# A change to a kernel

A Trainium2 kernel in raw Bass. Each change is traced through the code before it is run; then its result is given, and at the end why.

## The inputs

From the reference program:

~~~python
D_MODEL = 1024
BATCH = 1
SEQ = 512
DEPTH = 1
HEAD_DIM = 64
A_GROUPS = ((128, 1), (512, 4), (2048, 16))
A_HEADS = 4
B_Q_HEADS = 8
B_KV_HEADS = 2
B_GROUP = B_Q_HEADS // B_KV_HEADS
B_WINDOW = 128
C_HEADS = 4
X_HEADS = 4
MEM_LEN = 256
D_FF = -(-8 * D_MODEL // (3 * 256)) * 256
NUM_BUCKETS = 32
MAX_DISTANCE = 2048
BLOCK = 128
N_A_BIAS = len(A_GROUPS) * A_HEADS
N_BIAS_HEADS = N_A_BIAS + B_Q_HEADS
FGATE_BIAS = 3.0
NEG_INF = -1e30
LN_EPS = 1e-5
ALPHA = (2 * DEPTH) ** 0.25
BETA = (8 * DEPTH) ** -0.25
IN_SPLITS = (
    len(A_GROUPS) * A_HEADS * HEAD_DIM,
    len(A_GROUPS) * A_HEADS * HEAD_DIM,
    len(A_GROUPS) * A_HEADS * HEAD_DIM,
    B_Q_HEADS * HEAD_DIM,
    B_KV_HEADS * HEAD_DIM,
    B_KV_HEADS * HEAD_DIM,
    C_HEADS * HEAD_DIM,
    C_HEADS * HEAD_DIM,
    C_HEADS * HEAD_DIM,
    C_HEADS,
    3 * D_MODEL,
)
IN_WIDTH = sum(IN_SPLITS)
SPLIT_POINTS = [int(p) for p in np.cumsum(IN_SPLITS)[:-1]]
~~~

The reference program's inputs, by name, type and shape:

~~~text
x: float32 [1, 512, 1024]
mem: float32 [1, 256, 1024]
w_in: float32 [1, 1024, 6916]
b_in: float32 [1, 6916]
attn_sinks: float32 [1, 8]
w_branch_a: float32 [1, 256, 1024]
w_branch_b: float32 [1, 512, 1024]
w_branch_c: float32 [1, 256, 1024]
w_mix_out: float32 [1, 1024, 1024]
ln1_g: float32 [1, 1024]
ln1_b: float32 [1, 1024]
w_xq: float32 [1, 1024, 256]
w_xkv: float32 [1, 1024, 512]
w_xo: float32 [1, 256, 1024]
ln2_g: float32 [1, 1024]
ln2_b: float32 [1, 1024]
w_ffn_in: float32 [1, 1024, 5632]
w_ffn_out: float32 [1, 2816, 1024]
ln3_g: float32 [1, 1024]
ln3_b: float32 [1, 1024]
rel_bias: float32 [32, 20]
~~~

## The kernel

This version passes the check below. Parts that the changes do not touch are left out, as marked.

~~~python
from contextlib import ExitStack
import numpy as np
import concourse.bass as bass
from concourse import mybir
from concourse.alu_op_type import AluOpType as ALU
F32 = mybir.dt.float32
F32R = mybir.dt.float32r
BF16 = mybir.dt.bfloat16
ACT = mybir.ActivationFunctionType
P = 128
D = 1024
SEQ = 512
MEM = 256
DH = 64
KT = D // P
TT = SEQ // P
N_AH, N_G = 4, 3
N_BH, N_BKV, N_CH, N_XH = 8, 2, 4, 4
D_FF = 2816
# ... lines 20 to 29 left out
GATES = 3844
# ... lines 31 to 75 left out
PF = 79
PO = PF + 2 * (D_FF // P)
P_END = PO + D_FF // P
N_PAIR = D // 256
FF_T = D_FF // P
FF_PAIR = FF_T // 2
FRONT = ([("piece", 18), ("scores", 0), ("piece", 19), ("scores", 1), ("piece", 20), ("scores", 2), ("piece", 21),
          ("scores", 3), ("piece", 22), ("piece", 23), ("piece", 24), ("forward", 0), ("piece", 25), ("piece", 26),
          ("piece", 27), ("back", 0), ("piece", 28), ("piece", 29), ("turns", 0), ("piece", 30)])
# ... lines 85 to 91 stand in the diff
N_TAIL = 6
def products_in_order():
    order = []
    for n in range(N_BLOCK):
# ... lines 96 to 101 left out
        order += [("P6", n), ("P2", n), ("P7", n)]
    return order + [("P4", N_BLOCK - 1), ("P3", N_BLOCK - 1)]
PRODUCT = {key: m for m, key in enumerate(products_in_order())}
LAST = N_BLOCK - 1
def counted(p):
    return p if p < PO else p - 2 * N_BLOCK
# ... lines 108 to 124 left out
def make_jobs():
    jobs = []
    for h in range(N_AH):
        base, pair, part = 2048 * h, h - h % 2, h % 2
        even, odd = head_units(pair), head_units(pair + 1)
# ... lines 130 to 132 left out
        for at, kind, b0, first in ((1, "A1", 896, True), (3, "A2", 1408, False)):
# ... lines 134 to 147 left out
        pair, at = h - h % 2, [2048 * h + a for a in C_AT]
# ... lines 149 to 187 left out
def build_layer(nc, A, out):
# ... lines 189 to 238 left out
    w_f1 = A["w_ffn_in"][0].rearrange("(k p) n -> p k n", p=P)
# ... lines 240 to 243 left out
    with ExitStack() as ctx:
        def sem(name):
            return ctx.enter_context(nc.semaphore(name))
        def sb(name, shape, dt=F32, stack=None):
            return (stack or ctx).enter_context(nc.sbuf_tensor(name, shape, dt))
        sb("pad_base", [P, 96])
        raw = [sb(f"raw{i}", [P, 2048]) for i in range(2)]
        w_hi = [sb(f"w_hi{i}", [P, 1024], F32R) for i in range(2)]
        w_lo = [sb(f"w_lo{i}", [P, 1024], F32R) for i in range(2)]
        xt_hi = sb("xt_hi", [P, KT, SEQ], F32R)
        xt_lo = sb("xt_lo", [P, KT, SEQ], F32R)
# ... lines 255 to 297 left out
        sa = sb("sa", [P, 2, 512])
        ht = sb("ht", [P, 512])
# ... lines 300 to 334 left out
        with ExitStack() as keep:
# ... lines 336 to 345 left out
            with ExitStack() as st:
# ... lines 347 to 349 left out
                with ExitStack() as st2:
                    o_hi = sb("o_hi", [P, KT, SEQ], F32R, st2)
                    sb("pad_v", [P, PAD_V], F32, st2)
                    o_lo = sb("o_lo", [P, KT, SEQ], F32R, st2)
                    m_hi = sb("m_hi", [P, KT, SEQ], F32R, st2)
                    m_lo = sb("m_lo", [P, KT, SEQ], F32R, st2)
                with ExitStack() as st2:
                    x_hi = sb("x_hi", [P, 4, 1024], F32R, st2)
                    sb("pad_x", [P, PAD_V], F32, st2)
                    x_lo = sb("x_lo", [P, 4, 1024], F32R, st2)
# ... lines 360 to 364 left out
                xr = sb("xr", [P, SEQ], F32, st)
                xm = sb("xm", [P, SEQ], F32, st)
                sb("pad_c", [P, 2 * KT * SEQ + PAD_V - N_XH // 2 * MEM - 2 * N_XH * DH - 6 * 1024 - 3 * SEQ], F32, st)
                qx = sb("qx", [P, 2, SEQ], F32, st)
                probx = sb("probx", [P, 2, 2048], F32, st)
                ptx = sb("ptx", [P, PT_SLOTS, 512], F32, st)
                ox_hi = sb("ox_hi", [P, 2, SEQ], F32R, st)
                ox_lo = sb("ox_lo", [P, 2, SEQ], F32R, st)
# ... lines 373 to 380 stand in the diff
        raw_in = [sem(f"raw_in{i}") for i in range(2)]
        first_in = sem("first_in")
        first_hi, first_lo = sem("first_hi"), sem("first_lo")
        hi_done, lo_done, piece_done = sem("hi_done"), sem("lo_done"), sem("piece_done")
# ... lines 385 to 388 left out
        turned, turn_hi, turn_lo = sem("turned"), sem("turn_hi"), sem("turn_lo")
# ... lines 390 to 408 left out
        merge_step, ffn_step = sem("merge_step"), sem("ffn_step")
# ... lines 410 to 412 left out
            sem("rows_done"), sem("y_done"), sem("mean_done"), sem("sq_done"), sem("rstd_done"), sem("norm_done"), sem("gb_in"))
        memkv_out, xq_ps, xq_out, zero_ready = sem("memkv_out"), sem("xq_ps"), sem("xq_out"), sem("zero_ready")
# ... lines 415 to 423 stand in the diff
            sem("seed_done"), sem("u2_done"), sem("u3_done"), sem("c22_done"), sem("c12_done"))
        silu0_done, silu1_done = sem("silu0_done"), sem("silu1_done")
        m0_done, m1_done, hh_done = sem("m0_done"), sem("m1_done"), sem("hh_done")
# ... lines 427 to 471 left out
        def split_slot(p):
# ... lines 473 to 477 left out
            if PF + 2 <= p < PF + 4:
                return c_hi[:, PF + 3 - p, :], c_lo[:, PF + 3 - p, :]
            if p == PO:
                return s1_hi[:, :], s1_lo[:, :]
            if PO + FF_T - N_TAIL <= p < PO + FF_T - 2:
                i = 2 * (p - (PO + FF_T - N_TAIL))
                return (x[:, i:i + 2, :].rearrange("p k c -> p (k c)") for x in (xt_hi, xt_lo))
            return w_hi[p % 2][:, :], w_lo[p % 2][:, :]
        def quarter(x):
            return x[:, :].rearrange("p (k c) -> p k c", k=4)
        def x_sum(j, part):
            if j == 4:
                return (xt_hi, xt_lo)[part][:, 0:4, 256:512]
            return quarter(((s1_hi, s1_lo), (s2_hi, s2_lo), (s3_hi, s3_lo))[j - 1][part])
        def left_operand(kind, part):
            x = (xt_hi, xt_lo)[part]
            if kind == "P1":
                return x[:, 0:4, 0:256]
            if kind == "P2":
                return x[:, 4:8, 0:256]
# ... lines 498 to 504 stand in the diff
        def right_operand(kind, n):
            if kind == "P1":
                return w_quarter(n, 0, 0)
            if kind == "P2":
# ... lines 509 to 511 left out
            if kind == "P5":
                return w_t1[:, :, :]
            if kind == "P7":
# ... lines 515 to 521 stand in the diff
        def bank_b(n):
            return ps[:, 5 + 2 * (n % 2), 0:256]
        def bank_c(n):
            return ps[:, 2 + n % 2, 256:512]
        def held(n):
            return u_a if n % 2 == 0 else ht
        LO, HI = slice(0, 256), slice(256, 512)
        def slot_spent(p):
# ... lines 530 to 541 left out
            if PF <= p < PF + 2:
                return p - 3
            if PF + 2 <= p < PF + 4:
# ... lines 545 to 550 left out
        def raw_piece(p):
            hi, lo = split_slot(p)
            i, slot = piece_place(p)
# ... lines 554 to 573 left out
        def chunk_loads(c):
# ... lines 575 to 582 left out
            if p < PVBC:
                n0 = 256 * (c - 3)
# ... lines 585 to 590 left out
            if c < 13:
                n0 = QB + 256 * (c - 11)
# ... lines 593 to 595 left out
            if c < 16:
                n0 = QC + 256 * (c - 14)
# ... lines 598 to 608 left out
        CG, CM, CF, CO = 16, 32, 40, 40 + 2 * FF_PAIR
# ... lines 610 to 616 left out
        F_IN = [arrive_at[CF - 2], arrive_at[CF - 1]]
        block = ctx.enter_context(nc.Block())
        @block.sync
        def _(sp):
            first_chunk = raw[0][:, :].rearrange("p (k c) -> p k c", k=KT)
            for n, (t, hf) in enumerate(X_TURNS):
                if t < 2:
                    cols = slice(512 * hf, 512 * hf + 512)
                    sp.dma_start(x_nat[:, t, cols], A["x"][0, t * P:(t + 1) * P, cols]).then_inc(x_in[t, hf], 16)
                elif hf == 0:
                    sp.dma_start(x_nat[:, t, :], A["x"][0, t * P:(t + 1) * P, :]).then_inc(x_in[t, hf], 16)
                if n == 0:
                    sp.dma_start(first_chunk[:, 0:4, :], chunk_loads(0)[0][1][:, 0:4, :]).then_inc(first_in, 16)
            sp.dma_start(first_chunk[:, 4:8, :], chunk_loads(0)[0][1][:, 4:8, :]).then_inc(raw_in[0], 16)
            def load(c):
                if c >= 2:
                    sp.wait_ge(lo_done, last_piece(c - 2) + 1)
                for dst, src in chunk_loads(c):
                    sp.dma_start(dst, src).then_inc(raw_in[c % 2], 16)
            load(1)
            for i in range(3):
                rows = slice(N_BUCKETS * i, N_BUCKETS * i + N_BUCKETS)
                sp.dma_start(one_hot[rows, :], A["one_hot"]).then_inc(table_src, 16)
                sp.dma_start(rel[rows, :], A["rel_bias"]).then_inc(table_src, 16)
            for dst, src in ((b_rows[0:30, :], A["b_in"][0:1, 0:30 * P].rearrange("a (n p) -> (a n) p", p=P)),
# ... lines 642 to 647 left out
                sp.dma_start(dst, src).then_inc(small_in, 16)
            def tables(tab, rows, h0, nh, width, cols):
                for a in range(0, P, ROW_COPIES):
                    src = bass.AP(rows, h0 * ROW_COPIES * width + P - 1 - a,
                                  [[width - 1, ROW_COPIES], [ROW_COPIES * width, nh], [1, cols]])
                    sp.dma_start(tab[a:a + ROW_COPIES, h0:h0 + nh, :], src).then_inc(table_in, 16)
            for c in range(2, CG):
                load(c)
                if c == TAB_A_AFTER:
                    sp.wait_ge(seg_out, 16 * 4)
                    sp.wait_ge(mem_turned, 4)
# ... lines 659 to 663 left out
                if c == 3:
                    sp.dma_start(mem_nat[:, :, :], A["mem"][0].rearrange("(m p) n -> p m n", p=P)).then_inc(mem_in, 16)
            for i in range(N_PAIR):
                for q in range(4):
                    sp.wait_ge(lo_done, i * 8 + (PG + 2 * q - 2))
                    k8 = raw[q % 2][:, :].rearrange("p (k c) -> p k c", k=KT)
                    if q < 3:
                        n0 = GATES + q * D + i * 256
                        sp.dma_start(k8, w_in[:, :, n0:n0 + 256]).then_inc(raw_in[q % 2], 16)
                    else:
                        for w, (k0, k1) in zip(w_br, ((0, 2), (2, 6), (6, 8))):
                            sp.dma_start(k8[:, k0:k1, :], w[:, :, i * 256:(i + 1) * 256]).then_inc(raw_in[1], 16)
            for c in range(CM, CF):
                load(c)
                if c == CM:
                    sp.wait_ge(o_ab_lo, N_OUT_AB)
                    sp.wait_ge(o_lo_done, KT - N_OUT_AB)
                    sp.dma_start(resid[:, :, :], A["x"][0].rearrange("(t p) n -> p t n", p=P)).then_inc(resid_in, 16)
                    for i, w in enumerate(("ln1_g", "ln1_b")):
                        sp.dma_start(gb[:, i, :], A[w][0:1, :].to_broadcast([P, D])).then_inc(gb_in, 16)
# ... lines 684 to 701 stand in the diff
                if n < 2:
                    sp.wait_ge(op_lo, PRODUCT["P3", LAST - 1 + n] + 1)
                else:
                    sp.wait_ge(lo_done, counted(PO + 2 * n - 2))
                sp.dma_start(raw[n % 2][:, :].rearrange("p (k c) -> p k c", k=2),
                             w_f2[:, 2 * n:2 * n + 2, :]).then_inc(raw_in[n % 2], 16)
                if n == 1:
                    sp.wait_ge(prod_done, PRODUCT["P6", LAST] + 1)
                    for i, w in enumerate(("ln3_g", "ln3_b")):
                        sp.dma_start(gb[:, i, :], A[w][0:1, :].to_broadcast([P, D])).then_inc(gb_in, 16)
            for t in range(TT - 1):
                sp.wait_ge(norm_done, 2 * TT + t + 1)
                sp.dma_start(out[0, t * P:(t + 1) * P, :], resid[:, t, :]).then_inc(stored, 16)
            for c in range(2):
                sp.wait_ge(norm_done, 3 * TT + c)
                cols = slice(512 * c, 512 * c + 512)
                sp.dma_start(out[0, (TT - 1) * P:, cols], resid[:, TT - 1, cols]).then_inc(stored, 16)
            sp.wait_ge(stored, 16 * (TT + 1))
        @block.gpsimd
        def _(pool):
# ... lines 722 to 748 left out
            for i in range(2):
                pool.tensor_copy(rel_part[:, i, :], left).then_inc(pool_step, 1)
                pool.wait_ge(pool_step, steps + 2 + 2 * i)
                pool.tensor_tensor(rel_left[:, i, :], left, rel_part[:, i, :], ALU.subtract).then_inc(pool_step, 1)
# ... lines 753 to 784 left out
            for m in range(N_OUT_AB):
# ... lines 786 to 791 left out
                pool.tensor_tensor(o_lo[:, m, :], qk[:, OUT_TILES[m], :], o_hi[:, m, :].bitcast(F32),
                                   ALU.subtract).then_inc(o_ab_lo, 1)
            def widen_cross(pair):
                c = stat_col("X", 2 * pair, 0)
                pool.wait_ge(rsum_ready, N_OUT - N_AH + pair + 1)
                if pair:
                    pool.wait_ge(recip_ps, N_OUT - N_AH + 1)
# ... lines 799 to 818 stand in the diff
                t = n % TT
                if n == TT:
# ... lines 821 to 827 stand in the diff
                pool.tensor_tensor(rstd[:, t:t + 1], var[:, t:t + 1], half[:, 0:1], ALU.pow).then_inc(rstd_done, 1)
        @block.scalar
        def _(act):
            def split(p):
                c = chunk_of(p)
                act.wait_ge(raw_in[c % 2], arrive_at[c])
                if p == PO:
                    act.wait_ge(prod_done, PRODUCT["P5", LAST] + 1)
                elif PO < p < PO + 3 or PO + FF_T - N_TAIL <= p < PO + FF_T - 2:
                    act.wait_ge(prod_done, PRODUCT["P7", LAST] + 1 if p == PO + 1 else len(PRODUCT))
                elif p >= 2:
                    act.wait_ge(piece_done, counted(slot_spent(p)) if p < PO else counted(slot_spent(p) + 2) - 2)
                src, hi, _ = raw_piece(p)
                act.copy(hi, src).then_inc(hi_done, 1)
            def turn_drain(n, count):
                t, hf = n // 2, n % 2
                act.wait_ge(turned, count + 1)
                act.copy(xt_hi[:, 4 * hf:4 * hf + 4, t * P:(t + 1) * P],
                         ps[:, 2 * t + hf, :].rearrange("p (k c) -> p k c", k=4)).then_inc(turn_hi, 1)
            def first_split(q):
                act.wait_ge(first_in, 16)
                cols = slice(512 * q, 512 * q + 512)
                act.copy(w_hi[0][:, cols], raw[0][:, cols]).then_inc((first_hi, hi_done)[q], 1)
            def x_drain(n):
                t, hf = X_TURNS[n]
                act.wait_ge(turned, n + 1)
                act.copy(xt_hi[:, 4 * hf:4 * hf + 4, t * P:(t + 1) * P],
# ... lines 855 to 871 left out
            def pt_drain(n):
                if pt_count(n)[0] is pt_act:
# ... lines 874 to 878 left out
                    act.copy(turned_probs(n)[:, 0:w], ps[:, turn_bank(n), 0:w]).then_inc(pt_act, 1)
            def first_part(k):
                act.wait_ge(av_done, acc_end[2 * k] + 1)
                half_ = acc_half("A0", k)
                act.copy(qk[half_, k // 2, :], ps[half_, acc_bank(2 * k), :]).then_inc(acc_act, 1)
            def recip_copy(k):
                act.wait_ge(recip_ps, k - N_AH + 1)
                act.wait_ge(acc_dve, k - 1)
                act.copy(qk[:, T_RECIP + k % 2, :], ps[:, recip_bank(k), :]).then_inc(recip_out, 1)
            def cross_recip(pair):
# ... lines 889 to 891 left out
                act.copy(xr[:, :], ps[:, X_RECIP[pair], :]).then_inc(recip_out, 1)
            def cross_hi(u):
                cols = slice(256 * (u % 2), 256 * (u % 2) + 256)
                act.wait_ge(xm_done, u + 1)
                act.copy(ox_hi[:, u // 2, cols], xm[:, cols]).then_inc(ox_hi_done, 1)
# ... lines 897 to 956 left out
            def gate_iteration(i, last, first=False):
                for q in range(8):
# ... lines 959 to 964 left out
                    if q < 6:
                        br, b = q // 2, q % 2
                        act.wait_ge(piece_done, i * 8 + (p + 1))
                        act.activation(sg[:, q, :], ps[:, q, :], ACT.Sigmoid,
                                       bias=bias_t[:, bass.ds(i * 2 + (30 + 8 * br + b), 1)]).then_inc(sig_done, 1)
            def gate_split(i, q, wrap):
                p = PG + q
                c = q // 2
                slot = c % 2
                base = arrive_at[CG - 2 + slot]
                within = {0: 16, 1: 16, 2: 32, 3: 64}[c]
                act.wait_ge(raw_in[slot], (i + wrap) * G_ARR[slot] + (base + within))
                act.wait_ge(piece_done, (i + wrap) * 8 + (p - 1))
                v = raw[slot][:, :].rearrange("p (k c) -> p k c", k=KT)[:, :, (q % 2) * P:(q % 2 + 1) * P]
                act.copy(w_hi[p % 2][:, :].rearrange("p (k c) -> p k c", k=KT), v).then_inc(hi_done, 1)
# ... lines 980 to 1017 left out
            split(PF)
# ... lines 1019 to 1021 left out
            split(PF + 1)
# ... lines 1023 to 1031 left out
            split(PF + 2)
            split(PF + 3)
            square(TT + 2)
# ... lines 1035 to 1050 stand in the diff
                    return
                m = PRODUCT[kind, n]
# ... lines 1053 to 1084 stand in the diff
                act.activation(sa[:, 0, HI], bank_c(n), ACT.Silu).then_inc(silu0_done, 1)
            def silu_second(n):
# ... lines 1087 to 1102 stand in the diff
                    hold_u3(n - 1)
                    op_round("P3", n - 1)
# ... lines 1105 to 1132 stand in the diff
                    sum_round(4)
            split(PO)
            hold_u3(LAST)
# ... lines 1136 to 1138 left out
            round_second(LAST // 2)
# ... lines 1140 to 1144 left out
        def _(dve):
# ... lines 1146 to 1150 left out
            def f32(ap):
                return ap.bitcast(F32)
            def rest_of(p):
                dve.wait_ge(hi_done, counted(p) + 1)
                src, hi, lo = raw_piece(p)
                dve.tensor_tensor(lo, src, f32(hi), ALU.subtract).then_inc(lo_done, 1)
            def turn_drain(n, count):
# ... lines 1158 to 1160 left out
                dve.tensor_tensor(xt_lo[at], ps[:, 2 * t + hf, :].rearrange("p (k c) -> p k c", k=4),
                                  f32(xt_hi[at]), ALU.subtract).then_inc(turn_lo, 1)
            def first_rest(q):
                dve.wait_ge((first_hi, hi_done)[q], 1)
                cols = slice(512 * q, 512 * q + 512)
                dve.tensor_tensor(w_lo[0][:, cols], raw[0][:, cols], f32(w_hi[0][:, cols]),
                                  ALU.subtract).then_inc((first_lo, lo_done)[q], 1)
            def x_drain(n):
# ... lines 1169 to 1171 left out
                dve.tensor_tensor(xt_lo[at], ps[:, X_BANK[n], :].rearrange("p (k c) -> p k c", k=4),
                                  f32(xt_hi[at]), ALU.subtract).then_inc(turn_lo, 1)
# ... lines 1174 to 1181 left out
            def drain_piece(p):
                if p == PV0 + 1:
                    dve.wait_ge(piece_done, p + 1)
                    for b in range(2):
                        dve.tensor_tensor(va[:, 2 * b:2 * b + 2, 0:256], ps[:, b, :].rearrange("p (t c) -> p t c", t=2),
                                          bv[:, 0:256].unsqueeze(1).broadcast_to([P, 2, 256]), ALU.add).then_inc(proj_out, 1)
                elif p == PV12 + 3:
                    dve.wait_ge(piece_done, p + 1)
                    for t in range(TT):
                        dve.tensor_tensor(va[:, t, 256:768], ps[:, 2 + t, :], bv[:, 256:768], ALU.add).then_inc(proj_out, 1)
                elif PQA <= p < PVBC:
                    n = p - PQA
                    dve.wait_ge(piece_done, p + 1)
                    bank = (6, 7, 0, 1)[n % 4]
                    if n < 6:
# ... lines 1197 to 1200 left out
                        dve.tensor_scalar(dst, src, bias_t[:, n:n + 1], SCALE, ALU.add, ALU.mult).then_inc(proj_out, 1)
                    else:
# ... lines 1203 to 1205 left out
                        dve.tensor_scalar(dst, src, bias_t[:, n:n + 1], None, ALU.add).then_inc(proj_out, 1)
                elif p == PVBC + 3:
                    dve.wait_ge(piece_done, p + 1)
# ... lines 1209 to 1422 left out
            def gate_rest(i, q, wrap):
                p = PG + q
                slot = (q // 2) % 2
# ... lines 1426 to 1523 left out
            def memory_key_out(n):
                dve.wait_ge(piece_done, PKX + n + 1)
                dve.tensor_copy(kx[:, n, :], ps[:, n, 0:MEM]).then_inc(memkv_out, 1)
            def query_out(half_t, n):
                if half_t == 0:
                    dve.wait_ge(xq_ps, n + 1)
                else:
                    dve.wait_ge(piece_done, PXQ + n + 1)
# ... lines 1532 to 1569 left out
            dve.wait_ge(piece_done, PVX + 2)
# ... lines 1571 to 1576 left out
            rest_of(PF)
# ... lines 1578 to 1581 left out
            rest_of(PF + 1)
# ... lines 1583 to 1594 left out
            rest_of(PF + 2)
# ... lines 1596 to 1599 left out
            rest_of(PF + 3)
            norm_gamma(TT + 3)
# ... lines 1602 to 1617 stand in the diff
            def op_rest(kind, n):
                if n > LAST:
                    return
                m = PRODUCT[kind, n]
                dve.wait_ge(op_hi, m + 1)
# ... lines 1623 to 1629 stand in the diff
            def weight_t4(n):
                dve.wait_ge(op_lo, PRODUCT["P6", n] + 1)
                dve.tensor_tensor(w_t2[:, :, :], w_quarter(n, 1, 0), w_t2[:, :, :], ALU.subtract).then_inc(t4_done, 1)
            def add_c22(n):
                dve.wait_ge(u3_done, n + 1)
                dve.tensor_tensor(held(n)[:, HI], bank_b(n), held(n)[:, HI], ALU.add).then_inc(c22_done, 1)
            def add_c12(n):
                dve.wait_ge(prod_done, PRODUCT["P3", n] + 1)
                dve.wait_ge(u2_done, n + 1)
                dve.tensor_tensor(held(n)[:, LO], bank_b(n), held(n)[:, LO], ALU.add).then_inc(c12_done, 1)
            def times_left(j):
                dve.wait_ge(prod_done, PRODUCT["P2", 2 * j + 1] + 1)
                dve.wait_ge(silu0_done, 2 * j + 1)
                dve.tensor_tensor(sa[:, 0, LO], bank_a(1), sa[:, 0, LO], ALU.mult).then_inc(m0_done, 1)
            def times_right(j):
                dve.wait_ge(prod_done, PRODUCT["P4", 2 * j + 1] + 1)
                dve.wait_ge(silu0_done, 2 * j + 2)
                dve.tensor_tensor(sa[:, 0, HI], bank_c(1), sa[:, 0, HI], ALU.mult).then_inc(m0_done, 1)
            def times_second(j):
                dve.wait_ge(c22_done, 2 * j + 2)
                dve.wait_ge(c12_done, 2 * j + 2)
# ... lines 1651 to 1658 stand in the diff
                odd, j = n % 2, n // 2 - 1
                if n:
                    add_c22(n - 1)
                    op_rest("P3", n - 1)
                weight_t2(n)
# ... lines 1664 to 1673 stand in the diff
                op_rest("P1", n + 1)
                if not odd and n:
                    hidden_rest(j, 0)
                    times_second(j)
                op_rest("P4", n)
# ... lines 1679 to 1704 stand in the diff
            op_rest("P3", LAST)
            times_right(LAST // 2)
# ... lines 1707 to 1721 left out
        def _(pe):
            def mm3(dst, a_hi, a_lo, b_hi, b_lo, start, stop):
                pe.matmul(dst, a_hi, b_hi, start=start, stop=False)
                pe.matmul(dst, a_lo, b_hi, start=False, stop=False)
                return pe.matmul(dst, a_hi, b_lo, start=False, stop=stop)
            def tile_piece(p, bank, a_hi=xt_hi, a_lo=xt_lo, cols=slice(0, SEQ), at=0, signal=True, ks=range(KT)):
                wh, wl = (w.rearrange("p (k c) -> p k c", k=KT) for w in split_slot(p))
                n = cols.stop - cols.start
                for k in ks:
                    ins = mm3(ps[:, bank, at:at + n], wh[:, k, :], wl[:, k, :], a_hi[:, k, cols], a_lo[:, k, cols],
                              k == 0, k == KT - 1)
                if signal:
                    ins.then_inc(piece_done, 1)
# ... lines 1735 to 1739 left out
            def v_piece(p, k0, nk, cols, place, pick, x_hi=xt_hi, x_lo=xt_lo, tiles=TT):
                s = p % 2
                wh, wl = (w[s][:, 0:nk * cols].rearrange("p (k c) -> p k c", k=nk) for w in (w_hi, w_lo))
# ... lines 1743 to 1748 left out
                ins.then_inc(piece_done, 1)
# ... lines 1750 to 1756 left out
            def turn_x(n):
                t, hf = X_TURNS[n]
                pe.wait_ge(x_in[(t, hf) if t < 2 else (t, 0)], 16)
                if n >= 6:
                    pe.wait_ge(turn_lo, n - 6 + 1)
# ... lines 1762 to 1765 left out
            def values(p, t):
                pe.wait_ge(turn_lo, X_TURNS.index((t, p)) + 1)
# ... lines 1768 to 1778 left out
            for q in range(2):
                pe.wait_ge((first_hi, hi_done)[q], 1)
# ... lines 1781 to 2001 left out
            def gate_iteration(i, first=False):
# ... lines 2003 to 2015 left out
                for b in range(2):
# ... lines 2017 to 2023 left out
                    wh, wl = (w[p % 2][:, :].rearrange("p (k c) -> p k c", k=KT) for w in (w_hi, w_lo))
# ... lines 2025 to 2171 left out
            for q in range(2):
                pe.wait_ge(lo_done, PF + q + 1)
                pe.wait_ge(turn_lo, 4 * TT + q + 1)
# ... lines 2175 to 2178 left out
            pe.wait_ge(turn_lo, 4 * TT + 4)
            for q in range(2):
                by_part(q, xt_lo, range(KT), 0)
            for q in range(2, 4):
                pe.wait_ge(lo_done, PF + q + 1)
# ... lines 2184 to 2189 left out
            pe.wait_ge(turn_lo, 4 * TT + 8)
            by_part(0, xt_lo, range(KT), 256).then_inc(piece_done, 1)
            for q in range(1, 4):
                tile_piece(PF + q, q, cols=slice(256, 512), at=256)
            def product(kind, n):
                m = PRODUCT[kind, n]
                pe.wait_ge(op_lo, m + 1)
                if n == 0 and kind in ("P5", "P6", "P7", "P3"):
                    pe.wait_ge(sum_lo, {"P5": 1, "P6": 2, "P7": 3, "P3": 4}[kind])
# ... lines 2199 to 2207 left out
                elif kind == "P7":
# ... lines 2209 to 2215 left out
                dst = (bank_a if kind in ("P1", "P2") else bank_b if kind in ("P5", "P3") else bank_c)(n)
                clear = kind in ("P1", "P5")
                for k in range(4):
                    pe.matmul(dst, w_h[:, k, :], x_h[:, k, :], start=clear and k == 0, stop=False, skip_group_check=True)
# ... lines 2220 to 2225 stand in the diff
                    product("P4", n - 1)
                product("P5", n)
# ... lines 2228 to 2230 left out
                product("P2", n)
                product("P7", n)
            product("P4", LAST)
            product("P3", LAST)
            for k in range(FF_T - N_TAIL):
                pe.wait_ge(lo_done, counted(PO + k) + 1)
                pe.wait_ge(h_done, k + 1)
                for t in OUT_ORDER:
# ... lines 2239 to 2246 left out
                    for n in range(2):
                        ins = rows_part(PO + k, k, t, n, h_hi, h_lo, k == 0, False)
                ins.then_inc(piece_done, 1)
            for t in range(TT):
                rows_tail(PO, FF_T, N_TAIL, t, h_hi, h_lo, lambda k: pe.wait_ge(h_done, k + 1))
def v_piece_two(pe, p, w_hi, w_lo, x_hi, x_lo, ps, k0, tiles, place, mm3, pick, part=range(4)):
    wh, wl = (w[p % 2][:, :].rearrange("p (k c) -> p k c", k=4) for w in (w_hi, w_lo))
# ... lines 2254 to 2278 left out
~~~

## The check

Each version is built for the chip and then run in the instruction-level simulator with its race detector on. The run must end, and the outputs must be finite and agree with the reference within bounds. A version can fail by a data race, a semaphore race, a deadlock, NaN or inf, wrong values, a read of memory that it has not written, or a refusal by the build. The simulator fills memory that was never written with NaN and refuses most reads of bytes that still belong to an earlier tile. The race detector takes semaphore waits and drains, with what follows from them, as order. Queue order serves between TensorE's matmuls and transposes, except in the row-tile case below; on another engine it does not order a compute instruction's write after an earlier compute instruction's read, whatever the distance. It also counts as data races, when nothing orders them, two engines on one PSUM bank and 32-partition quadrant, reads included; two matmuls from different row tiles of one tiling mode into one bank and quadrant; and two Pool instructions in which different Q7 cores both read or both write the same 16 partitions, the cores being counted from each operand's start partition. A wait on an engine's compute instruction covers its earlier compute instructions. Most reads of SBUF or PSUM bytes last written under another tensor's name are refused, padding included.

## Change 1, to the kernel above

~~~diff
--- before.py
+++ after.py
@@ -85,7 +85,9 @@
 AMID_SCORES = 24
 GATE_AHEAD = 2
 OUT_ORDER = [0, 2, 1, 3]
-N_BLOCK = 2 * (D_FF // P // 2 - 1)
+N_WHOLE = 2
+H_WHOLE = 2 * N_WHOLE
+N_BLOCK = 2 * (D_FF // P // 2 - N_WHOLE)
 X_TURNS = [(0, 0), (1, 0), (0, 1), (1, 1), (2, 0), (2, 1), (3, 0), (3, 1)]
 X_BANK = (2, 3, 4, 5, 6, 7, 2, 3)
 BY_HALVES = (TT, TT + 1)
@@ -373,8 +375,8 @@
             with ExitStack() as st:
                 h_hi = sb("h_hi", [P, FF_T, SEQ], F32R, st)
                 with ExitStack() as st2:
-                    sb("hold_h", [P, 6 * SEQ], F32, st2)
-                    sums = sb("sums", [P, 8, 4, 256], F32, st2)
+                    sb("hold_h", [P, 8 * SEQ], F32, st2)
+                    sums = sb("sums", [P, 7, 4, 256], F32, st2)
                 h_lo = sb("h_lo", [P, FF_T, SEQ], F32R, st)
                 s3_hi = sb("s3_hi", [P, D], F32R, st)
         ps = ctx.enter_context(nc.psum_tensor("ps", [P, 8, 512], F32))
@@ -415,9 +417,7 @@
         xm_done, ox_hi_done, oxl_done = sem("xm_done"), sem("ox_hi_done"), sem("oxl_done")
         silu_done, h_done = sem("silu_done"), sem("h_done")
         half_in = [sem(f"half_in{i}") for i in range(2)]
-        left_sum, sum_done, sum3_done, sum_hi, sum_lo = (
-            sem("left_sum"), sem("sum_done"), sem("sum3_done"), sem("sum_hi"), sem("sum_lo"))
-        right_sum = sem("right_sum")
+        x_kept, x_whole, sum_done, sum_hi, sum_lo = sem("x_kept"), sem("x_whole"), sem("sum_done"), sem("sum_hi"), sem("sum_lo")
         t1_done, t2_done, t3_done, t4_done = sem("t1_done"), sem("t2_done"), sem("t3_done"), sem("t4_done")
         op_hi, op_lo, prod_done = sem("op_hi"), sem("op_lo"), sem("prod_done")
         seed_done, u2_done, u3_done, c22_done, c12_done = (
@@ -498,7 +498,7 @@
             if kind == "P4":
                 return x[:, 4:8, 256:512]
             return x_sum({"P5": 1, "P6": 2, "P7": 3, "P3": 4}[kind], part)
-        F11, F12, F21, F22, SUM1, SUM2, SUM3, SUM4 = (sums[:, i, :, :] for i in range(8))
+        F11, F12, F21, SUM1, SUM2, SUM3, SUM4 = (sums[:, i, :, :] for i in range(7))
         def w_quarter(n, row, col):
             k8 = raw[n % 2][:, :].rearrange("p (k c) -> p k c", k=KT)
             return k8[:, 4 * row:4 * row + 4, P * col:P * col + P]
@@ -515,7 +515,7 @@
                 return w_quarter(n, 0, 1)
             return w_t2[:, :, :]
         def op_slot(m, part):
-            w = (w_hi, w_lo)[part][m % 4 // 2]
+            w = (w_hi, w_lo)[part][(m + 2) % 4 // 2]
             return quarter(w[:, 512 * (m % 2):512 * (m % 2) + 512])
         def bank_a(n):
             return ps[:, 4 + 2 * (n % 2), 0:256]
@@ -684,18 +684,20 @@
             sp.wait_ge(norm_done, TT)
             for i, w in enumerate(("ln2_g", "ln2_b")):
                 sp.dma_start(gb[:, i, :], A[w][0:1, :].to_broadcast([P, D])).then_inc(gb_in, 16)
-            for q in range(2):
-                sp.wait_ge(lo_done, PF + 2 * q - 2)
-                sp.dma_start(raw[q][:, :].rearrange("p (k c) -> p k c", k=KT),
-                             w_f1[:, :, q * D_FF:q * D_FF + 256]).then_inc(raw_in[q], 16)
+            for i in range(N_WHOLE):
+                for q in range(2):
+                    sp.wait_ge(lo_done, i * 4 + (PF + 2 * q - 2))
+                    n0 = i * 256 + q * D_FF
+                    sp.dma_start(raw[q][:, :].rearrange("p (k c) -> p k c", k=KT),
+                                 w_f1[:, :, n0:n0 + 256]).then_inc(raw_in[q], 16)
             for n in range(N_BLOCK):
                 q = n % 2
                 if n < 2:
-                    sp.wait_ge(lo_done, PF + 2 * q + 2)
+                    sp.wait_ge(lo_done, 4 * N_WHOLE + PF + 2 * q - 2)
                 else:
                     sp.wait_ge(op_lo, PRODUCT["P3", n - 2] + 1)
                 k8 = raw[q][:, :].rearrange("p (k c) -> p k c", k=KT)
-                n0 = (1 + n // 2) * 256 + q * D_FF
+                n0 = (N_WHOLE + n // 2) * 256 + q * D_FF
                 sp.dma_start(k8[:, 0:4, :], w_f1[:, 0:4, n0:n0 + 256]).then_inc(half_in[q], 16)
                 sp.dma_start(k8[:, 4:8, :], w_f1[:, 4:8, n0:n0 + 256]).then_inc(raw_in[q], 16)
             for n in range(FF_PAIR):
@@ -799,20 +801,13 @@
                 by_head = rsum[:, c:c + 2 * TT].rearrange("p (h t) -> p t h", t=TT)
                 pool.tensor_copy(xw[:, :, :].rearrange("p t (h d) -> p t h d", h=2),
                                  by_head.unsqueeze(3).to_broadcast([P, TT, 2, DH])).then_inc(recip_wide, 1)
-            def left_sums():
-                pool.wait_ge(turn_lo, 4 * TT + 4)
-                pool.tensor_tensor(F11, xt_hi[:, 0:4, LO].bitcast(F32), xt_lo[:, 0:4, LO].bitcast(F32), ALU.add).then_inc(left_sum, 1)
-                pool.tensor_tensor(F12, xt_hi[:, 4:8, LO].bitcast(F32), xt_lo[:, 4:8, LO].bitcast(F32), ALU.add).then_inc(left_sum, 1)
-                pool.wait_ge(left_sum, 1)
-                pool.wait_ge(right_sum, 1)
-                pool.tensor_tensor(SUM3, F11, F21, ALU.subtract).then_inc(sum3_done, 1)
             def weight_sums(n):
                 pool.wait_ge(half_in[n % 2], 16 * (1 + n // 2))
                 if n:
                     pool.wait_ge(t2_done, n)
                     pool.wait_ge(op_lo, PRODUCT["P5", n - 1] + 1)
                 pool.tensor_tensor(w_t1[:, :, :], w_quarter(n, 0, 1), w_quarter(n, 0, 0), ALU.subtract).then_inc(t1_done, 1)
-                pool.wait_ge(raw_in[n % 2], F_IN[n % 2] + 16 * (2 + n // 2))
+                pool.wait_ge(raw_in[n % 2], F_IN[n % 2] + 16 * (N_WHOLE + 1 + n // 2))
                 pool.wait_ge(t1_done, n + 1)
                 pool.tensor_tensor(w_quarter(n, 0, 1), w_quarter(n, 1, 1), w_quarter(n, 0, 1), ALU.subtract).then_inc(t3_done, 1)
             for n in range(3 * TT):
@@ -821,7 +816,6 @@
                     widen_cross(0)
                     widen_cross(1)
                 if n == 2 * TT:
-                    left_sums()
                     for b in range(N_BLOCK):
                         weight_sums(b)
                 pool.wait_ge(var_done, n + 1)
@@ -1035,16 +1029,26 @@
             square(TT + 3)
             turn_tile(2, 2)
             turn_tile(2, 3)
-            def first_silu(q):
-                act.wait_ge(piece_done, PF + q + 1)
+            def ffn_split(i, q):
+                p = PF + q
+                slot = q // 2
+                act.wait_ge(raw_in[slot], F_IN[slot] + 16 * (i + 1))
+                act.wait_ge(piece_done, 4 * i + p - 1)
+                v = raw[slot][:, :].rearrange("p (k c) -> p k c", k=KT)[:, :, (q % 2) * P:(q % 2 + 1) * P]
+                act.copy(w_hi[p % 2][:, :].rearrange("p (k c) -> p k c", k=KT), v).then_inc(hi_done, 1)
+            def first_silu(i, q):
+                act.wait_ge(piece_done, 4 * i + PF + q + 1)
+                if i:
+                    act.wait_ge(h_done, 2 * i)
                 act.activation(sa[:, q, :], ps[:, q, :], ACT.Silu).then_inc(silu_done, 1)
+            def keep_x(t):
+                at = slice(P * (t - 2), P * (t - 2) + P)
+                act.wait_ge(turn_lo, 4 * TT + 2 * t + 1)
+                act.copy(F21[:, :, at], ps[:, 2 * t, :].rearrange("p (k c) -> p k c", k=4)).then_inc(x_kept, 1)
             def sum_round(j):
-                if j == 3:
-                    act.wait_ge(sum3_done, 1)
-                else:
-                    act.wait_ge(sum_done, min(j, 3))
+                act.wait_ge(sum_done, j + 1)
                 if j == 4:
-                    act.wait_ge(piece_done, PF + 4)
+                    act.wait_ge(piece_done, PF + 4 * N_WHOLE)
                 act.copy(x_sum(j, 0), (SUM1, SUM2, SUM3, SUM4)[j - 1]).then_inc(sum_hi, 1)
             def op_round(kind, n):
                 if n > LAST:
@@ -1053,32 +1057,32 @@
                 if kind == "P1":
                     act.wait_ge(half_in[n % 2], 16 * (1 + n // 2))
                 elif kind in ("P2", "P3"):
-                    act.wait_ge(raw_in[n % 2], F_IN[n % 2] + 16 * (2 + n // 2))
+                    act.wait_ge(raw_in[n % 2], F_IN[n % 2] + 16 * (N_WHOLE + 1 + n // 2))
                 else:
                     act.wait_ge({"P5": t1_done, "P6": t2_done, "P7": t3_done, "P4": t4_done}[kind], n + 1)
                 if m >= 4:
                     act.wait_ge(prod_done, m - 3)
                 else:
-                    act.wait_ge(piece_done, PF + 2)
+                    act.wait_ge(piece_done, PF + 4 * N_WHOLE - (m < 2))
                 act.copy(op_slot(m, 0), right_operand(kind, n)).then_inc(op_hi, 1)
             def seed(n):
                 act.wait_ge(prod_done, PRODUCT["P1", n] + 1)
                 if n < 2:
-                    act.wait_ge(h_done, n + 1)
+                    act.wait_ge(h_done, H_WHOLE - 1 + n)
                 elif n % 2:
                     act.wait_ge(m0_done, 2 * (n // 2))
                 act.copy(bank_c(n), bank_a(n)).then_inc(seed_done, 1)
             def hold_u2(n):
                 act.wait_ge(prod_done, PRODUCT["P6", n] + 1)
                 if n % 2:
-                    act.wait_ge(h_done, 2 * (n // 2) + 2)
+                    act.wait_ge(h_done, H_WHOLE + 2 * (n // 2))
                 act.copy(held(n)[:, LO], bank_c(n)).then_inc(u2_done, 1)
             def hold_u3(n):
                 act.wait_ge(prod_done, PRODUCT["P7", n] + 1)
                 act.copy(held(n)[:, HI], bank_c(n)).then_inc(u3_done, 1)
             def silu_left(n):
                 act.wait_ge(prod_done, PRODUCT["P2", n] + 1)
-                act.wait_ge(h_done, n + 1)
+                act.wait_ge(h_done, H_WHOLE + n - 1)
                 act.activation(sa[:, 0, LO], bank_a(n), ACT.Silu).then_inc(silu0_done, 1)
             def silu_right(n):
                 act.wait_ge(prod_done, PRODUCT["P4", n] + 1)
@@ -1087,16 +1091,16 @@
                 act.wait_ge(c22_done, n + 1)
                 act.wait_ge(c12_done, n + 1)
                 if n == 0:
-                    act.wait_ge(h_done, 2)
+                    act.wait_ge(h_done, H_WHOLE)
                 else:
                     act.wait_ge(m1_done, n // 2)
                 act.activation(sa[:, 1, :], u_a[:, :], ACT.Silu).then_inc(silu1_done, 1)
             def round_first(j):
                 act.wait_ge(m0_done, 2 * j + 2)
-                act.copy(h_hi[:, 2 * j + 2, :], sa[:, 0, :]).then_inc(hh_done, 1)
+                act.copy(h_hi[:, H_WHOLE + 2 * j, :], sa[:, 0, :]).then_inc(hh_done, 1)
             def round_second(j):
                 act.wait_ge(m1_done, j + 1)
-                act.copy(h_hi[:, 2 * j + 3, :], ht[:, :]).then_inc(hh_done, 1)
+                act.copy(h_hi[:, H_WHOLE + 2 * j + 1, :], ht[:, :]).then_inc(hh_done, 1)
             def ffn_block(n):
                 odd, j = n % 2, n // 2 - 1
                 if n:
@@ -1105,28 +1109,35 @@
                 seed(n)
                 op_round("P6", n)
                 if odd:
+                    silu_left(n - 1)
                     silu_right(n - 1)
                 op_round("P2", n)
                 op_round("P7", n)
+                if odd and n > 1:
+                    round_second(j)
                 if not odd and n:
                     round_first(j)
                 hold_u2(n)
                 op_round("P1", n + 1)
                 if odd:
                     silu_second(n - 1)
-                else:
-                    silu_left(n)
                 op_round("P4", n)
                 op_round("P5", n + 1)
-                if not odd and n:
-                    round_second(j)
-            first_silu(0)
+            keep_x(2)
+            keep_x(3)
+            first_silu(0, 0)
+            first_silu(0, 1)
+            ffn_split(1, 0)
             sum_round(1)
-            first_silu(1)
+            ffn_split(1, 1)
+            first_silu(1, 0)
             sum_round(2)
+            ffn_split(1, 2)
+            first_silu(1, 1)
+            sum_round(3)
+            ffn_split(1, 3)
             op_round("P1", 0)
             op_round("P5", 0)
-            sum_round(3)
             for n in range(N_BLOCK):
                 ffn_block(n)
                 if n == 0:
@@ -1602,16 +1613,29 @@
             norm_end(TT + 3)
             turn_tile(2, 2)
             turn_tile(2, 3)
-            def first_hidden(b):
-                dve.wait_ge(piece_done, PF + b + 3)
-                dve.wait_ge(silu_done, b + 1)
-                if b:
-                    dve.wait_ge(h_done, 1)
+            def ffn_rest(i, q):
+                p = PF + q
+                slot, w = q // 2, p % 2
+                dve.wait_ge(hi_done, 4 * i + p + 1)
+                v = raw[slot][:, :].rearrange("p (k c) -> p k c", k=KT)[:, :, (q % 2) * P:(q % 2 + 1) * P]
+                dve.tensor_tensor(w_lo[w][:, :].rearrange("p (k c) -> p k c", k=KT), v,
+                                  f32(w_hi[w][:, :]).rearrange("p (k c) -> p k c", k=KT), ALU.subtract).then_inc(lo_done, 1)
+            def first_hidden(i, b):
+                f = 2 * i + b
+                dve.wait_ge(piece_done, 4 * i + PF + b + 3)
+                dve.wait_ge(silu_done, f + 1)
+                if f:
+                    dve.wait_ge(h_done, f)
                 dve.tensor_tensor(ht[:, :], ps[:, 2 + b, :], sa[:, b, :], ALU.mult).then_inc(ffn_step, 1)
-                dve.wait_ge(ffn_step, 2 * b + 1)
-                dve.tensor_copy(h_hi[:, b, :], ht[:, :]).then_inc(ffn_step, 1)
-                dve.wait_ge(ffn_step, 2 * b + 2)
-                dve.tensor_tensor(h_lo[:, b, :], ht[:, :], f32(h_hi[:, b, :]), ALU.subtract).then_inc(h_done, 1)
+                dve.wait_ge(ffn_step, 2 * f + 1)
+                dve.tensor_copy(h_hi[:, f, :], ht[:, :]).then_inc(ffn_step, 1)
+                dve.wait_ge(ffn_step, 2 * f + 2)
+                dve.tensor_tensor(h_lo[:, f, :], ht[:, :], f32(h_hi[:, f, :]), ALU.subtract).then_inc(h_done, 1)
+            def first_sum(t):
+                at = slice(P * (t - 2), P * (t - 2) + P)
+                dve.wait_ge(x_kept, t - 1)
+                dve.tensor_tensor(SUM1[:, :, at], ps[:, 2 * t + 1, :].rearrange("p (k c) -> p k c", k=4), F21[:, :, at],
+                                  ALU.add).then_inc(sum_done, 1)
             def sum_rest(j):
                 dve.wait_ge(sum_hi, j)
                 dve.tensor_tensor(x_sum(j, 1), (SUM1, SUM2, SUM3, SUM4)[j - 1], f32(x_sum(j, 0)), ALU.subtract).then_inc(sum_lo, 1)
@@ -1623,7 +1647,7 @@
                 dve.tensor_tensor(op_slot(m, 1), right_operand(kind, n), f32(op_slot(m, 0)), ALU.subtract).then_inc(op_lo, 1)
             def weight_t2(n):
                 dve.wait_ge(t1_done, n + 1)
-                dve.wait_ge(raw_in[n % 2], F_IN[n % 2] + 16 * (2 + n // 2))
+                dve.wait_ge(raw_in[n % 2], F_IN[n % 2] + 16 * (N_WHOLE + 1 + n // 2))
                 if n:
                     dve.wait_ge(op_lo, PRODUCT["P4", n - 1] + 1)
                 dve.tensor_tensor(w_t2[:, :, :], w_quarter(n, 1, 1), w_t1[:, :, :], ALU.subtract).then_inc(t2_done, 1)
@@ -1651,8 +1675,8 @@
                 dve.wait_ge(silu1_done, j + 1)
                 dve.tensor_tensor(ht[:, :], ht[:, :], sa[:, 1, :], ALU.mult).then_inc(m1_done, 1)
             def hidden_rest(j, second):
-                f = 2 * j + 2 + second
-                dve.wait_ge(hh_done, f - 1)
+                f = H_WHOLE + 2 * j + second
+                dve.wait_ge(hh_done, 2 * j + second + 1)
                 dve.tensor_tensor(h_lo[:, f, :], ht[:, :] if second else sa[:, 0, :], f32(h_hi[:, f, :]),
                                   ALU.subtract).then_inc(h_done, 1)
             def ffn_block(n):
@@ -1664,10 +1688,10 @@
                 op_rest("P6", n)
                 if not odd and n:
                     times_right(j)
+                op_rest("P2", n)
+                op_rest("P7", n)
                 if odd and n > 1:
                     hidden_rest(j, 1)
-                op_rest("P2", n)
-                op_rest("P7", n)
                 weight_t4(n)
                 if n:
                     add_c12(n - 1)
@@ -1679,26 +1703,33 @@
                 op_rest("P5", n + 1)
                 if odd:
                     times_left(n // 2)
-            dve.wait_ge(turn_lo, 4 * TT + 8)
-            dve.tensor_tensor(F21, f32(xt_hi[:, 0:4, HI]), f32(xt_lo[:, 0:4, HI]), ALU.add).then_inc(right_sum, 1)
-            dve.tensor_tensor(F22, f32(xt_hi[:, 4:8, HI]), f32(xt_lo[:, 4:8, HI]), ALU.add).then_inc(right_sum, 1)
-            dve.wait_ge(right_sum, 2)
-            dve.tensor_tensor(SUM1, F21, F22, ALU.add).then_inc(sum_done, 1)
-            dve.wait_ge(left_sum, 2)
-            dve.wait_ge(sum_done, 1)
+            dve.wait_ge(turn_lo, 4 * TT + 4)
+            dve.tensor_tensor(F11, f32(xt_hi[:, 0:4, LO]), f32(xt_lo[:, 0:4, LO]), ALU.add).then_inc(x_whole, 1)
+            dve.tensor_tensor(F12, f32(xt_hi[:, 4:8, LO]), f32(xt_lo[:, 4:8, LO]), ALU.add).then_inc(x_whole, 1)
+            first_sum(2)
+            first_sum(3)
+            dve.wait_ge(sum_done, 2)
+            dve.wait_ge(x_whole, 2)
             dve.tensor_tensor(SUM2, SUM1, F11, ALU.subtract).then_inc(sum_done, 1)
-            dve.wait_ge(sum_done, 2)
+            dve.tensor_tensor(SUM3, F11, F21, ALU.subtract).then_inc(sum_done, 1)
+            dve.wait_ge(sum_done, 4)
             dve.tensor_tensor(SUM4, F12, SUM2, ALU.subtract).then_inc(sum_done, 1)
+            first_hidden(0, 0)
+            ffn_rest(1, 0)
+            first_hidden(0, 1)
             sum_rest(1)
-            first_hidden(0)
+            ffn_rest(1, 1)
+            sum_rest(2)
+            ffn_rest(1, 2)
+            first_hidden(1, 0)
+            ffn_rest(1, 3)
+            sum_rest(3)
             op_rest("P1", 0)
             op_rest("P5", 0)
-            sum_rest(2)
             for n in range(N_BLOCK):
                 ffn_block(n)
                 if n == 0:
-                    first_hidden(1)
-                    sum_rest(3)
+                    first_hidden(1, 1)
                     sum_rest(4)
             rest_of(PO)
             add_c22(LAST)
@@ -2220,6 +2251,16 @@
                     pe.matmul(dst, w_l[:, k, :], x_h[:, k, :], start=False, stop=False, skip_group_check=True)
                     ins = pe.matmul(dst, w_h[:, k, :], x_l[:, k, :], start=False, stop=k == 3, skip_group_check=True)
                 ins.then_inc(prod_done, 1)
+            for q in range(4):
+                if q == 0:
+                    pe.wait_ge(silu_done, 2)
+                if q == 2:
+                    pe.wait_ge(h_done, 2)
+                pe.wait_ge(lo_done, 4 + PF + q + 1)
+                wh, wl = (w[(PF + q) % 2][:, :].rearrange("p (k c) -> p k c", k=KT) for w in (w_hi, w_lo))
+                for k in range(KT):
+                    ins = mm3(ps[:, q, :], wh[:, k, :], wl[:, k, :], xt_hi[:, k, :], xt_lo[:, k, :], k == 0, k == KT - 1)
+                ins.then_inc(piece_done, 1)
             for n in range(N_BLOCK):
                 product("P1", n)
                 if n:
~~~

### Trace

1. The hunks, in order.
- Constants: `N_WHOLE=2`, `H_WHOLE=4`, `N_BLOCK` 20→18, `LAST`=17.
- `hold_h` 6→8 tiles, `sums` 8→7 planes.
- Semaphores: `x_kept`, `x_whole` replace four.
- `F22` dropped.
- `op_slot` shifted by two.
- SP: a second whole pair loaded into `raw`; waits on `lo_done`.
- Pool: `left_sums` removed; `raw_in` offset.
- ACT: `ffn_split`, `keep_x` (banks 4, 6), rescaled waits, `silu_left` and `round_second` moved.
- DVE: `ffn_rest`, `first_sum` (banks 5, 7), all sums, `hidden_rest` moved.
- PE: four new pieces into banks 0-3.

2. Counts. PF=79, PO=123. `counted(PO)` = 123−36 = 87 = PF+8, and eight pieces now precede it. Each `raw_in[q]` receives 2+9 = 11 loads, against 1+10 before, so later arrival values stand. `ffn_split(1,q)` waits `F_IN+32`; block n waits `F_IN+16*(3+n//2)`. Both match the load order.

3. Is `raw` reloaded while read? Load i=1 waits `lo_done` 81 and 83, the rests of pieces 79-80 and 81-82. Blocks 0 and 1 wait 85 and 87, after `ffn_rest(1,1)` and `ffn_rest(1,3)`. Each rest waits `hi_done` 4+p+1 (84 for q=0, the first copy after `split(PF+3)`), so ACT's read is covered too.

4. Weight slots. Pieces (1,0)..(1,3) use w[1], w[0], w[1], w[0]. `ffn_split` waits `piece_done` 82, 83, 84, 85. At 84 piece (1,0) has left w[1]; at 85 piece (1,1) has left w[0]. `op_slot` m=0,1 gives w[1], waiting 87−1 = 86, the end of (1,2). m=2,3 gives w[0], waiting 87. At the far end there are 126 products: m=122,123 (P2, P7 of LAST) give 124%4//2 = 0, w[0]; `split(PO+1)`, p=124, writes w[0] after `P7, LAST`. m=124,125 give w[1]; p=125 waits `len(PRODUCT)`. The shift restores the parity.

5. Aliasing of `sums` with `h_lo`. 8 + 7×2 = 22 tiles, the same size. `F11` sits on tiles 8-9. `h_lo[:, 8]` is first written by `hidden_rest(2,0)` in block 6. The last read of `sums` is `sum_rest(4)`; PE's `P3, 0` waits `sum_lo` 4, and `prod_done` → ACT → `hh_done` carries the order. Tiles 0-7 overlap only `hold_h`. What occupied those bytes in the previous phase is partly in lines left out.

6. New PSUM reads. `turn_drain` uses bank `2*t+hf`, so tile 2 holds banks 4, 5 and tile 3 banks 6, 7. `keep_x(2)` waits `turn_lo` 21, `keep_x(3)` waits 23: DVE's reads of banks 4 and 6, given two counts per tile from 16 (`turn_tile` is left out). `first_sum` reads banks 5 and 7, whose ACT drains are followed by `keep_x` or by `turn_hi`; `x_kept` t−1 orders `F21`. One PSUM input per DVE instruction, fp32 outputs in SBUF: legal. Can PE overwrite these banks early? `product("P1",0)` (bank 4) and `P5, 0` (bank 5) wait `op_lo`, incremented on DVE after `first_sum`, and itself after `op_hi`, incremented on ACT after `keep_x`. By the check's rule a wait on an engine's compute instruction covers its earlier compute instructions, which closes it.

7. Sums. `sum_done`: 1, 2 from `first_sum`, 3 `SUM2`, 4 `SUM3`, 5 `SUM4`. `sum_round(j)` waits j+1: 2, 3, 4, 5. `SUM2` follows waits on `sum_done` 2 and `x_whole` 2; `SUM4` follows 4. Bank 2t holds k 0:4 of tokens 128t onward, so `F21` and `SUM1 = F21 + F22` keep their meaning, now from the unsplit value. `sum_round(4)` overwrites `xt_hi[:, 0:4, 256:512]` after `piece_done` 87, when the last whole piece has read it.

8. Banks 0-3, `sa`, `ht`. PE q=0 waits `silu_done` 2 (banks 0, 1 read); q=2 waits `h_done` 2 (banks 2, 3 read). `first_silu(1,q)` waits `h_done` 2 before rewriting `sa`. `first_hidden(1,b)` waits pieces 86, 87 and `silu_done` 3, 4. `seed(0)` writes bank 2 after `h_done` 3, `seed(1)` bank 3 after 4. Columns: n0=256 gives hidden tiles 2, 3; block 0 begins at 512, tile 4 = `H_WHOLE`; the last is 4+16+1 = 21.

9. Does the prologue cycle? DVE `sum_rest(2)` needs ACT `sum_round(2)`, behind `first_silu(1,0)`, which needs piece 84 and `h_done` 2; both come from `ffn_rest(1,0)` and `first_hidden(0,1)`, earlier on DVE. `first_silu(1,1)` needs `ffn_rest(1,1)`, also earlier. `first_hidden(1,0)` needs piece 86, from `ffn_rest(1,2)` just before it. `ffn_split(1,3)` needs only piece 85. `seed(1)` needs `first_hidden(1,1)`, after DVE's block 0, whose `op_rest` calls all wait on ACT's block 0. Every wait has its producer ahead of it.

10. `silu_left` moved. In block 1, `silu_left(0)` waits `h_done` 3, the last reader of `sa[:,0]`. In block 3, `silu_left(2)` waits 5, `hidden_rest(0,0)` in DVE block 2. In block 17, `silu_left(16)` waits 19, f=18. It reads bank 4; in blocks 1 to 15 PE's next write there is `P1, n+1`, behind `op_lo`, behind `op_round("P1", n+1)`, later on ACT in the same block. `silu0_done` still counts left then right, as `times_left` (2j+1) and `times_right` (2j+2) expect. PE's per-kind waits in lines 2199-2215 are left out.

11. `round_second` moved. Block 3 has j=0 and waits `m1_done` 1 from DVE block 2. `hh_done` runs 1 (`round_first`, block 2), then 2; `hidden_rest(0,1)` waits 2. It now stands after `op_rest("P7")`, matching ACT's order, so DVE does not block operands ACT has yet to follow. `hold_u2(3)` rewrites `ht` after `h_done` 6, which is that rest and covers ACT's own read. Block 17 does j=7; the tail does `round_second(8)`. No index is skipped.

12. Removed Pool waits: `turn_lo` 20, `left_sum`, `right_sum`. `weight_sums(0)` now starts on `half_in[0]`, whose DMA waits `lo_done` 85, a DVE instruction after all turn drains and sums. That is a later point than the waits removed.

13. Weighing. No fault was found in the printed lines; counts, parities and queue orders agree. The riskiest new access is `keep_x` reading banks 4 and 6 between DVE's drain and PE's `P1`, closed by `act.wait_ge(turn_lo, 4 * TT + 2 * t + 1)` and `pe.wait_ge(op_lo, m + 1)`. The remaining risk lies in omitted lines. The version is expected to pass.

Verdict before the run: it passes the check (chance of passing: 85 in 100).

### Result

The version passed the check. It also gave the right result on a Trainium2 chip.

## Why change 1 passed

A near version failed with a data race:

~~~text
PsumBankConflict: PSUM bank conflict (core 0): Activation READ(ps) and the earlier DVE READ(ps) both use PSUM bank 4, partitions 0-31, and nothing orders them: the earlier instruction is DVE instruction #604 and engine Activation is only synchronized with DVE instructions through #603.
Prior Instruction I-3084 : DVE TensorTensor wait:S[turn_hi]>=21 out=[dt.float32r@xt_lo_set+256:[[4096, 128], [512, 4], [1, 128]]] in=[dt.float32@ps_set+2048:[[4096, 128], [1, 512]], dt.float32@xt_hi_set+256:[[4096, 128], [512, 4], [1, 128]]] op=AluOpType.subtract  update:S[turn_lo]++1
[cut]
~~~

From that version to this one:

~~~diff
--- before.py
+++ after.py
@@ -1044,4 +1044,5 @@
             def keep_x(t):
                 at = slice(P * (t - 2), P * (t - 2) + P)
+                act.wait_ge(turn_lo, 4 * TT + 2 * t + 1)
                 act.copy(F21[:, :, at], ps[:, 2 * t, :].rearrange("p (k c) -> p k c", k=4)).then_inc(x_kept, 1)
             def sum_round(j):
~~~

The tightest place is the new ACT read of the transposed tiles in PSUM. `keep_x(2)` copies `ps[:, 2 * t, :]`, bank 4, which DVE's `turn_drain` also reads to form `xt_lo`. That DVE instruction starts once `turn_hi` reaches 21, which releases nothing on ACT, so ACT's next read can overlap it. The line `act.wait_ge(turn_lo, 4 * TT + 2 * t + 1)` gives 16+4+1 = 21 for bank 4 and 23 for bank 6, and holds ACT until DVE's read has completed.

The near version lacked that line. Its message names the prior instruction as I-3084, waiting on `turn_hi>=21`, reading `ps_set+2048` (4×512, bank 4) and incrementing `turn_lo`; ACT was ordered only through DVE #603, one short of #604. The ACT instruction is cut from the message; the wait just before the `keep_x` copy is the only line that differs, and `keep_x(2)` is the ACT read of bank 4 that follows it.

The rule is in the message and in the Trainium skill, "PSUM — Partial Sum Buffer": two engines on one bank and quadrant collide even when both only read, which raises an error and mostly returns wrong data. The near version on a chip: not run. ACT's own `turn_drain` of bank 4 is safe because DVE waits on `turn_hi`.

The trace in hindsight. The forecast was right. Step 6 decided it, computing `turn_lo` 21 and 23 for banks 4 and 6; it rested on the left-out `turn_tile`, and the message's `turn_hi>=21` on bank 4 confirms the count. Step 12 is loose: `half_in[0]` waits `lo_done` 85, "after all turn drains and sums", yet `sum_rest(2)`, `sum_rest(3)` and `sum_rest(4)` follow `ffn_rest(1, 1)`; of the sums only the two `x_whole` instructions, the five `sum_done` instructions and `sum_rest(1)` precede it, and its conclusion stands. Step 1 miscounts: `x_kept` and `x_whole` replace three semaphores (`left_sum`, `sum3_done`, `right_sum`), not four. Steps 5 and 10 also rested on left-out lines (earlier tenants of `sums`, PE's per-kind waits); the pass settles both for this run.

To carry over. When a change adds a read of a PSUM bank on ACT or DVE, list every other engine's access to that bank, reads included, and find a semaphore wait whose count reaches that instruction's completion.
